# A change to a kernel

A Trainium2 kernel in Tile for eight cores. Each change is traced through the code before it is run; then its result is given, and at the end why.

## The inputs

From the reference program:

~~~python
D_MODEL = 1024
BATCH = 1
SEQ = 256
DEPTH = 2
CHUNK = 64
N_A = DEPTH // 2
N_B = DEPTH - N_A
D_FF = 2816
GMLP_WIDTH = 4 * D_MODEL
GMLP_HALF = GMLP_WIDTH // 2
GMLP_WINDOW = 128
GMLP_GROUPS = 8
GMLP_GROUP_DIM = GMLP_HALF // GMLP_GROUPS
N_HEADS = 16
HEAD_DIM = D_MODEL // N_HEADS
LEFT_CHUNKS = 8
BAND = (LEFT_CHUNKS + 1) * CHUNK
LEFT_PAD = LEFT_CHUNKS * CHUNK
MAX_REL = 4 * CHUNK
N_REL = (CHUNK - 1) + MAX_REL + 1
ALPHA = (2.0 * DEPTH) ** 0.25
BETA = (8.0 * DEPTH) ** -0.25
LN_EPS = 1e-5
N_MOD = 9
kernel_name = "hybrid_gmlp_yoco_chunk_attention_encoder"
_drawn_inputs = setup_float32
def setup_float32(seed: int = 0) -> dict:
    key = jax.random.key(0)
    ks = jax.random.split(key, 24)
    D = D_MODEL
    f32 = jnp.float32
    nrm = lambda k, shape: jax.random.normal(k, shape, dtype=f32)
    v_scale = jnp.concatenate([jnp.ones((D,), f32), jnp.full((D,), BETA, f32)])
    return {
        "x": nrm(ks[0], (BATCH, SEQ, D)),
        "c": nrm(ks[1], (BATCH, D)),
        "w_ada": nrm(ks[2], (DEPTH, D, N_MOD * D)) * (0.1 * D ** -0.5),
        "b_ada": nrm(ks[3], (DEPTH, N_MOD * D)) * 0.01,
        "ln_g": 1.0 + 0.01 * nrm(ks[4], (DEPTH, 3, D)),
        "ln_b": 0.01 * nrm(ks[5], (DEPTH, 3, D)),
        "ffn_gu": nrm(ks[6], (DEPTH, 2, D, 2 * D_FF)) * D ** -0.5,
        "ffn_down": nrm(ks[7], (DEPTH, 2, D_FF, D)) * (BETA * D_FF ** -0.5),
        "gmlp_w_in": nrm(ks[8], (N_A, D, GMLP_WIDTH)) * D ** -0.5,
        "gmlp_b_in": 0.01 * nrm(ks[9], (N_A, GMLP_WIDTH)),
        "gmlp_ln_g": 1.0 + 0.01 * nrm(ks[10], (N_A, GMLP_HALF)),
        "gmlp_ln_b": 0.01 * nrm(ks[11], (N_A, GMLP_HALF)),
        "gmlp_w_s": nrm(ks[12], (N_A, GMLP_GROUPS, GMLP_WINDOW, GMLP_WINDOW)) * (0.5 * GMLP_WINDOW ** -0.5),
        "gmlp_b_s": 1.0 + 0.01 * nrm(ks[13], (N_A, GMLP_GROUPS, GMLP_WINDOW)),
        "gmlp_w_out": nrm(ks[14], (N_A, GMLP_HALF, D)) * (BETA * GMLP_HALF ** -0.5),
        "w_ada_kv": nrm(ks[15], (D, 2 * D)) * (0.1 * D ** -0.5),
        "b_ada_kv": 0.01 * nrm(ks[16], (2 * D,)),
        "w_kv": nrm(ks[17], (D, 2 * D)) * D ** -0.5 * v_scale[None, :],
        "attn_w_q": nrm(ks[18], (N_B, D, D)) * D ** -0.5,
        "attn_rel_bias": 0.5 * nrm(ks[19], (N_B, N_HEADS, N_REL)),
        "attn_w_o": nrm(ks[20], (N_B, D, D)) * (BETA * D ** -0.5),
    }
def setup_float32(seed=0):
    import zlib
    import numpy as np
    out = dict(_drawn_inputs(seed))
    spreads = {}
    factors = {'b_ada': 8.0,
     'gmlp_b_in': 8.0,
     'gmlp_ln_g': 64.0,
     'gmlp_ln_b': 64.0,
     'gmlp_b_s': 54.774,
     'w_ada_kv': 5.077,
     'b_ada_kv': 27.216,
     'attn_rel_bias': 4.599}
    for name, (base, spread) in spreads.items():
        noise = np.random.default_rng([zlib.crc32(name.encode()), seed]).standard_normal(out[name].shape)
        drawn = base * np.exp(spread * noise) if base else spread * noise
        out[name] = __import__('jax').numpy.asarray(drawn.astype(out[name].dtype))
    for name, factor in factors.items():
        out[name] = (out[name] * factor).astype(out[name].dtype)
    return out
def setup_inputs():
    return {k: jnp.asarray(v).astype(jnp.bfloat16) for k, v in setup_float32(0).items()}
~~~

## The kernel

This version passes the check below. Parts that the changes do not touch are left out, as marked.

~~~python
import concourse.bass as bass
from concourse import mybir
F32 = mybir.dt.float32
F32R = mybir.dt.float32r
BF16 = mybir.dt.bfloat16
ALU = mybir.AluOpType
ACT = mybir.ActivationFunctionType
AX = mybir.AxisListType
C8 = ("core_a", "core_b", "hbm")
ALPHA = (2.0 * 2) ** 0.25
EPS = 1e-5
CS = (0, 128, 224)
FF = 352
ORDER = """
mod0 A:rstd,mm0,mm1,rbc,e0,e1,mm2 vec mA A:f0,f1,e2 sx0 A:f2 w4 vec2 own0 w2 rA1 g0 pa0 pb0 A:d01,d2,evac tx1 w5 mod1 sx1
B:rstd,mm0,mm1,rbc,e0,e1,mm2 late rA2 own1 B:f0,f1 A:res,sum B:e2,f2 A:zs B:d01,d2 A:z B:evac A:q lg:5 pg A:rstd,gv pg2
B:res,sum,zs mB gelu B:z,q A:gvst,gu B:rstd rB1 g1 A:gu2,gvar pa1 fo1.0 B:gv,gvst,gu lg:8 pb1 A:gvn B:gu2 A:gus fo1.1 rB2 B:gvar
A:gd,evac g2 B:gvn A:res,sum B:gus A:zs,z,q pa2 B:gd,evac,res A:rstd,mm0 lg:13 A:mm1,rbc silu B:sum A:e0,e1,mm2,f0 fo2.0 pb2 fo2.1
B:zs A:f1,e2 fo2.2 A:f2,d01 mC B:z,q A:d2,evac B:rstd rC1 rC2 B:mm0 A:res B:mm1,rbc A:sum B:e0 A:zs B:e1,mm2 g3 A:z,q B:f0,f1,e2
A:rstd,mm0 lg:18 B:f2,d01,d2 pa3 fo3.0 pb3 A:mm1 B:evac A:rbc B:res A:e0,e1,mm2 fo3.1 fo3.2 B:sum A:f0,f1 B:zs,z,q A:e2,f2,d01
B:rstd,mm0,mm1,rbc,e0,e1,mm2 pkv A:d2 B:f0 A:evac mD B:f1,e2,f2 kv0 kv1 rD1 rD2 B:d01,d2 A:res,sum B:evac,res g4 A:zs,z,q B:sum
exp B:zs A:rstd B:z,q A:aq lg:14 A:rbc B:rstd,aq A:aqf B:rbc pa4 fo4.0 pb4 A:as0 B:aqf A:as1,at0 B:as0,as1 A:at1,ao B:at0,at1
A:aoT B:ao A:ad,evac B:aoT,ad A:res B:evac,res A:sum g5 A:zs,z,q B:sum,zs A:rstd,mm0 lg:1 B:z,q pa5 B:rstd A:mm1 silu2 A:rbc B:mm0
A:e0,e1 B:mm1,rbc fo5.0 pb5 fo5.1 fo5.2 A:mm2,f0 B:e0,e1,mm2 A:f1,e2 B:f0,f1 A:f2 B:e2,f2 A:d01,d2,evac,res B:d01,d2,evac,res
A:sum,zs,z,q B:sum,zs,z,q A:rstd B:rstd A:out B:out
"""
def input_shard_spec():
    return {
        "ffn_down": (None, None, C8, None),
        "gmlp_ln_g": (None, C8),
        "gmlp_ln_b": (None, C8),
        "gmlp_w_s": (None, C8, None, None),
        "gmlp_b_s": (None, C8, None),
        "gmlp_w_out": (None, C8, None),
        "attn_w_q": (None, None, C8),
        "attn_rel_bias": (None, C8, None),
        "attn_w_o": (None, C8, None),
    }
def kernel(tc, ins, outs):
    nc = tc.nc
    out = outs[0]
    G = [list(range(8))]
    with tc.sbuf_pool(name="sb", bufs=1) as sb, tc.sbuf_pool(name="wk", bufs=1) as wk, tc.psum_pool(
        name="pa", bufs=5
    ) as pa, tc.psum_pool(name="pb", bufs=1) as pb:
        cnt = [0]
        def T(shape, dt, name="t"):
            cnt[0] += 1
            return sb.tile(shape, dt, name=f"{name}_{cnt[0]}")
        def R(shape, dt, slot):
            return sb.tile(shape, dt, name="slot_" + slot)
        def K(shape, dt, name, h="x"):
            return wk.tile(shape, dt, name=f"k_{name}_{h}")
        def P():
            return pa.tile([128, 512], F32, name="mm")
        def PS(h="x", shape=(128, 512), dt=F32):
            return pb.tile(list(shape), dt, name=f"st_{h}")
        queue, depth, holding = [], [4], [False]
        held, gate = [], []
        def dma(out, in_):
# ... lines 61 to 64 left out
            if gate:
                tc.add_manual_dep(
# ... lines 67 to 71 left out
            if len(queue) >= depth[0]:
                tc.add_manual_dep(
# ... lines 74 to 84 left out
        def small(out, in_):
            later.append((out, in_))
        def held_small(out, in_):
            held.append(lambda: nc.sync.dma_start(out=out, in_=in_))
        def rows(dst, r, ap, n):
            small(dst[r : r + n, :], ap.rearrange("(q p) -> q p", p=128))
        ones = T([128, 128], F32, "ones")
        nc.gpsimd.memset(ones[:], 1.0)
        identf = T([128, 128], F32, "identf")
        nc.gpsimd.affine_select(out=identf[:], in_=ones[:], pattern=[[-1, 128]], compare_op=ALU.is_equal, fill=0.0,
                                base=0, channel_multiplier=1)
        ident = T([128, 128], BF16, "ident")
        nc.vector.tensor_copy(ident[:], identf[:])
        identm = T([128, 128], BF16, "identm")
        nc.vector.tensor_scalar(identm[:], identf[:], -1.0 / 1024, None, ALU.mult)
        anti = T([128, 128], BF16, "anti")
# ... lines 101 to 105 left out
        on16 = T([128, 128], BF16, "on16")
        nc.vector.memset(on16[:], 1.0)
        mean16 = T([128, 1], BF16, "mean16")
# ... lines 109 to 112 left out
        RBT = {}
# ... lines 114 to 120 left out
        def table(func):
            nc.scalar.activation(dummy[:], nhalf[:], func)
        r1 = T([128, 128], BF16, "r1")
        r2 = T([128, 128], BF16, "r2")
        r3 = T([128, 128], BF16, "r3")
        xt = T([128, 2, 1024], BF16, "xt")
        def vec(eng, dst, r, ap, n):
            eng.dma_start(out=dst[r : r + n, :], in_=ap.rearrange("(q p) -> q p", p=128))
# ... lines 129 to 145 left out
        def load_gu(l, i):
            wg = R([128, 8, 2, FF], BF16, "gu00" if l + i == 2 else f"gu{l}{i}")
            src = ins["ffn_gu"][l, i].rearrange("(k p) n -> p k n", p=128)
            for k in range(0, 8, 2):
                for t in range(2):
                    dma(wg[:, k : k + 2, t, :], src[:, k : k + 2, bass.ds(pid * FF + t * 2816, FF)])
            return wg
        def load_dn(l, i):
            wd = R([128, 3, 1024], BF16, "dn00" if l + i == 2 else f"dn{l}{i}")
            dsrc = ins["ffn_down"][l, i]
            if l + i == 2:
                for q in range(2):
                    dma(wd[0:32, 2, q * 512 : (q + 1) * 512], zeros[0][0:32])
            else:
                nc.vector.memset(wd[0:32, 2, :], 0.0)
            for c in range(2):
                dma(wd[:, c, :], dsrc[c * 128 : c * 128 + 128])
            dma(wd[32:128, 2, :], dsrc[256:352])
            return wd
        WG, WD = {}, {}
# ... lines 166 to 173 left out
        w_in = T([128, 8, 2, 256], BF16, "win")
# ... lines 175 to 180 left out
        ws = T([128, 128], BF16, "ws")
# ... lines 182 to 204 left out
        w_kv = T([128, 8, 2, 128], BF16, "wkv")
# ... lines 206 to 209 left out
        w_q = T([128, 8, 128], BF16, "wq")
        for k in range(0, 8, 4):
            dma(w_q[:, k : k + 4], ins["attn_w_q"][0].rearrange("(k p) n -> p k n", p=128)[:, k : k + 4])
        rb = T([128, 2, 256], BF16, "rb")
# ... lines 214 to 220 left out
        WO = []
        def load_o():
            WO.append(R([128, 1, 1024], BF16, "ada0"))
            dma(WO[0][:, 0, :], ins["attn_w_o"][0])
# ... lines 225 to 227 left out
        def X(name, shape, dt):
            plan[name] = T(shape, dt, "rx")
# ... lines 230 to 248 left out
        ET = mybir.EngineType
        order = tc.manual_schedule(engines={ET.PE, ET.Activation, ET.DVE, ET.Pool, ET.SP})
        with tc.collective(replica_groups=G, shared_outs=[plan[n][:] for n in names], sems=len(names)) as cc, order:
            sem = dict(zip(names, cc.sems))
            def bcast(name, src):
                dst = plan[name]
                d = dst[:, :, 0 : src.shape[-1]]
                cc.remote_dma_broadcast_einops(d, src, remote_sem=sem[name], repeat="R p f -> S p R f")
                cc.wait_inc(sem[name], 16, acquire=[d])
                return dst
            def bias_column(name, key):
                nc.gpsimd.tensor_copy(plan[name][:, :, 128:129], B[key][:].unsqueeze(2))
            def a2a(name, src):
                dst = plan[name]
                cc.remote_dma_broadcast_einops(dst[:], src, remote_sem=sem[name], rearrange="R P S F -> S P R F")
                cc.wait_inc(sem[name], 16, acquire=[dst[:]])
                return dst
            pr = PS("x", (128, 128), BF16)
            nc.tensor.transpose(pr[:, 0:80], r1[0:80, :], ident[0:80, 0:80])
            ca = T([128, 8], BF16, "ca")
            nc.scalar.activation(ca[:], pr[:, 0:8], ACT.Silu)
            c1 = T([128, 72], F32, "c1")
            nc.vector.tensor_copy(c1[:], pr[:, 8:80])
# ... lines 272 to 274 left out
            def sum_x(h):
                nc.scalar.activation(junk[:], xt[:, h, :], ACT.Copy, scale=ALPHA / 8, accum_out=sx[:, h : h + 1])
# ... lines 277 to 279 left out
            def warm(n):
                scratch = PS() if n else None
                for _ in range(n):
                    nc.tensor.matmul(scratch[:], lhsT=ident[:], rhs=wsrc[:], start=True, stop=True)
            def filler():
                scratch = P()
                nc.tensor.matmul(scratch[:], lhsT=ident[:], rhs=wsrc[:], start=True, stop=True)
            def modmm(ps, o0, w, nq, q0=0):
                for q in range(nq):
                    for k in range(8):
                        nc.tensor.matmul(ps[:, o0 + q : o0 + q + 1], lhsT=w[:, k, (q0 + q) * 128 : (q0 + q + 1) * 128], rhs=ca[:, k : k + 1],
                                         start=k == 0, stop=k == 7)
            psx = []
            def transpose_x(h):
                ps = [pa.tile([128, 4, 128], BF16, name="mm") for _ in range(2)]
                for k in range(8):
                    nc.tensor.transpose(ps[k // 4][:, k % 4, :], xt[:, h, k * 128 : (k + 1) * 128], ident[:])
                psx.append(ps)
            xo = T([128, 2, 128], BF16, "xo")
            transpose_x(0)
            ps = PS()
# ... lines 301 to 310 left out
            def modulate(h):
                for k in range(4):
                    nc.vector.tensor_scalar(h0[h][:, k, :], psx[h][0][:, k, :], M0[:, 8 + k : 9 + k], M0[:, k : k + 1], ALU.mult, ALU.add)
                    c = 4 + k
                    nc.scalar.activation(h0[h][:, c, :], psx[h][1][:, k, :], ACT.Identity, scale=M0[:, 8 + c : 9 + c], bias=M0[:, c : c + 1])
            def own_x(h):
                nc.vector.tensor_copy(xo[:, h], xt[:, h, bass.ds(pidv * 128, 128)])
                p = PS()
                nc.tensor.matmul(p[:, 0:128], lhsT=xo[:, h, :], rhs=ident[:], start=True, stop=True)
                nc.scalar.activation(ax[h][:], p[:, 0:128], ACT.Copy, scale=ALPHA)
            MOD = T([128, 18, 8], F32, "MOD")
            cv = T([128, 128], F32, "cv")
            own = T([128, 12], F32, "own")
            ga16 = T([128, 6], BF16, "ga16")
            SB = T([128, 6], F32, "SB")
            lg = cv[:, 0:48].rearrange("p (n c) -> p n c", c=8)
            lb = cv[:, 48:96].rearrange("p (n c) -> p n c", c=8)
            A, B, GB = {}, {}, {}
            def vectors():
                pc = PS("x", (128, 2, 128), BF16)
                nc.tensor.transpose(pc[:, 0, 0:100], r3[0:100, :], ident[0:100, 0:100])
                nc.tensor.transpose(pc[:, 1, 0:104], r2[0:104, :], ident[0:104, 0:104])
                nc.vector.tensor_copy(cv[:, 0:100], pc[:, 0, 0:100])
                nc.vector.tensor_copy(c2[:], pc[:, 1, 0:104])
            def vectors2():
                nc.vector.tensor_copy(own[:], cv[:, 0:96].rearrange("p (m c) -> p m c", c=8)[:, :, bass.ds(pidv, 1)].rearrange("p m o -> p (m o)"))
                a5 = T([128, 1], F32, "A5")
                nc.vector.tensor_copy(a5[:], own[:, 5:6])
                A[5] = a5
                nc.vector.tensor_scalar(ga16[:], own[:, 0:6], ALPHA / 8, None, ALU.mult)
                lbs = T([128, 6], F32, "lbs")
                nc.vector.reduce_sum(lbs[:], lb, axis=AX.X)
                p = PS()
                nc.tensor.matmul(p[:, 0:6], lhsT=ones[:], rhs=lbs[:], start=True, stop=True)
                nc.vector.tensor_scalar(SB[:], p[:, 0:6], ALPHA / 8, None, ALU.mult)
                nc.vector.tensor_scalar(own[:], own[:], ALPHA, None, ALU.mult)
            def mods(group):
                w, q0, nq, cc_, c0, m0_ = {"A": (ada1, 0, 3, c1, 16, 0), "B": (ada1, 3, 4, c1, 40, 3), "C": (ada2, 0, 3, c2, 0, 9),
                                           "D": (ada2, 3, 6, c2, 24, 12)}[group]
                ps = PS()
                modmm(ps, 0, w[:].rearrange("p k q n -> p k (q n)"), nq, q0)
                ntot = nq
                if group == "B":
                    modmm(ps, 4, vkv, 2)
                    ntot = 6
                ms = T([128, ntot], F32, "ms")
                nc.vector.tensor_tensor(ms[:, 0:nq], ps[:, 0:nq], cc_[:, bass.ds(pidv * nq + c0, nq)], ALU.add)
                if group == "B":
                    nc.vector.tensor_tensor(ms[:, 4:6], ps[:, 4:6], c2[:, bass.ds(pidv * 2 + 88, 2)], ALU.add)
                r = bcast("mod" + group, ms[:])
                def rest(first=True, second=True):
                    if first:
                        receive()
                    if second:
                        derive()
                def receive():
                    nc.vector.tensor_copy(MOD[:, m0_ : m0_ + nq, :].rearrange("p m c -> p (m c)").rearrange("p (r q) -> p r q", r=8), r[:, :, 0:nq])
                    if group == "B":
                        nc.vector.tensor_copy(MOD[:, 7:9, :].rearrange("p m c -> p (m c)").rearrange("p (r q) -> p r q", r=8), r[:, :, 4:6])
                def derive():
                    cl = {"A": [(0, 0, 1)], "B": [(1, 1, 4), ("kv", 2, 7)], "C": [(2, 2, 9)], "D": [(3, 3, 12), (4, 4, 15)]}[group]
                    for key, n, j in cl:
                        a = T([128, 1], F32, "A")
                        b = T([128, 8], F32, "B")
                        b16 = T([128, 8], BF16, "B16")
                        nc.vector.scalar_tensor_tensor(a[:], MOD[:, j + 1, bass.ds(pidv, 1)], 1.0, lg[:, n, bass.ds(pidv, 1)], ALU.add, ALU.mult)
                        nc.vector.scalar_tensor_tensor(b[:], MOD[:, j + 1, :], 1.0, lb[:, n, :], ALU.add, ALU.mult)
                        nc.vector.tensor_tensor(b16[:], b[:], MOD[:, j, :], ALU.add)
                        A[key], B[key] = a, b16
                return rest
            later_part = {}
            def gates(n, nk, w):
# ... lines 383 to 387 left out
                GB[n] = gb
                pg = PS("x", (128, 8, 128), BF16)
                for k in range(8):
                    nc.tensor.transpose(pg[:, k, :], g16[:, k : k + 1].broadcast_to([128, 128]), ident[:])
                def part(q):
                    nc.scalar.activation(gb[:, q * 512 : (q + 1) * 512], pg[:, q * 4 : q * 4 + 4, :].rearrange("p a b -> p (a b)"), ACT.Copy)
                def fold(c):
                    t = w or WO[0]
                    nc.gpsimd.tensor_tensor(t[:, c, 512:1024], t[:, c, 512:1024], gb[:, 512:1024], ALU.mult)
                later_part[n] = part, fold
            def rstd(n, h, qr):
                v = K([128, 2], F32, "v1", h)
                nc.vector.reduce_sum(v[:], qr[:].rearrange("p r s -> p s r"), axis=AX.X)
                r = K([128, 1], F32, f"r{n % 2}", h)
                nc.gpsimd.tensor_tensor(r[:], v[:, 0:1], nhalf[:], ALU.pow)
                return r, v
            def start_st(n, h, r, v):
                st = K([128, 3], F32, "st3", h)
                nc.scalar.activation(st[:, 2:3], v[:, 1:2], ACT.Identity, scale=r[:], bias=SB[:, n : n + 1])
                return st
            def rstd_bc(n, h, r):
                pr = PS(h)
                nc.tensor.matmul(pr[:, 0:128], lhsT=r[:].bitcast(F32R).broadcast_to([128, 128]), rhs=identf[:].bitcast(F32R), start=True, stop=True)
                rbt = RBT[n % 2, h]
                nc.vector.tensor_copy(rbt[:, 0:128], pr[:, 0:128])
                return rbt
            def residual(n, h, z, rbt):
                xn = K([128, 128], F32, "xn", h)
                nc.vector.scalar_tensor_tensor(xn[:], z[:], own[:, n : n + 1], rbt[:, 0:128], ALU.mult, ALU.mult)
                nc.scalar.activation(ax[h][:], xn[:], ACT.Identity, bias=own[:, 6 + n : 7 + n])
            def down(pd, c, nk, lhs, rhs):
                for q in range(2):
                    nc.tensor.matmul(pd[q][:], lhsT=lhs, rhs=rhs(q), start=c == 0, stop=c == nk - 1)
            def finish(n, h, st, pd, post):
                ys = K([128, 8, 128], BF16, "ys", h)
                gb = GB[n]
                pv = [p[:].rearrange("p (a b) -> p a b", a=4) for p in pd]
                gv = gb[:].rearrange("p (a b) -> p a b", a=8)
                nc.vector.scalar_tensor_tensor(ys[:, 0:4], pv[0], 1.0, gv[:, 0:4], ALU.mult, ALU.mult, accum_out=st[:, 0:1])
                if n == 0:
                    nc.vector.scalar_tensor_tensor(ys[:, 4:8], pv[1], 1.0, gv[:, 4:8], ALU.mult, ALU.mult, accum_out=st[:, 1:2])
                else:
                    nc.scalar.activation(ys[:, 4:8], pv[1], ACT.Copy, accum_out=st[:, 1:2])
                sr = bcast(("s", n, h), st[:])
                yr = a2a(("y", n, h), ys[:])
                yield "evac"
                post()
                if n < 5:
                    bias_column(("z", n, h), n)
                if n == 2:
                    bias_column(("zk", h), "kv")
                yield "res"
                py = PS(h)
                nm = K([128, 1], BF16, "nm", h)
                with nc.allow_low_precision("mean"):
                    nc.vector.reduce_sum(nm[:], sr[:], axis=AX.XY)
                nc.tensor.matmul(py[:, 0:128], lhsT=identf[:].bitcast(F32R), rhs=ax[h][:].bitcast(F32R), start=True, stop=False)
                for r in range(8):
                    nc.tensor.matmul(py[:, 0:128], lhsT=yr[:, r, :], rhs=ident[:], start=False, stop=False)
                nc.tensor.matmul(py[:, 0:128], lhsT=nm[:].broadcast_to([128, 128]), rhs=identm[:], start=False, stop=True)
                yield "sum"
                zs = K([128, 128], BF16, "zs", h)
                nc.vector.tensor_scalar(zs[:], py[:, 0:128], A[n][:], None, ALU.mult)
                zr = bcast(("z", n, h), zs[:])
                yield "zs"
                z = K([128, 128], BF16, "z", h)
                nc.scalar.activation(z[:], py[:, 0:128], ACT.Copy)
                z2 = K([128, 128], BF16, "z2", h)
                nc.scalar.activation(z2[:], py[:, 0:128], ACT.Square)
                if n == 2:
                    zk = K([128, 128], BF16, "zk", h)
                    nc.vector.tensor_scalar(zk[:], py[:, 0:128], A["kv"][:], None, ALU.mult)
                pq = PS(h)
                nc.tensor.matmul(pq[:, 1:2], lhsT=z[:], rhs=ga16[:, n : n + 1], start=True, stop=True)
                nc.tensor.matmul(pq[:, 0:1], lhsT=z2[:], rhs=mean16[:], start=True, stop=True)
                yield "z"
                sq = K([128, 2], F32, "sq", h)
                nc.vector.tensor_tensor(sq[:], pq[:, 0:2], eps2[:], ALU.add)
                qr = bcast(("q", n, h), sq[:])
                if n == 2:
                    at["zk", h] = bcast(("zk", h), zk[:])
                yield "q"
                return z, zr, qr
            def ffn(n, l, i, h, z, zr, qr):
# ... lines 472 to 476 left out
                def mm(c):
                    pg = P()
                    w = 128 if n == 0 else 129
                    for t in range(2):
                        for k in range(8):
                            i = nc.tensor.matmul(pg[:, t * w : (t + 1) * w], lhsT=wg[:, k, t, CS[c] : CS[c] + 128], rhs=zr[:, k, 0:w],
                                             start=k == 0, stop=k == 7)
                    mark(i)
                    return pg
                sg, t2 = {}, {}
                def epi1(c, pg):
                    sg[c] = K([128, 128], F32, f"sg{c}", h)
                    if n == 0:
                        t2[c] = pg[:, 128:256]
                        nc.scalar.activation(sg[c][:], pg[:, 0:128], ACT.Silu)
                    else:
                        t = K([128, 2, 129], F32, f"t2{c}", h)
                        nc.vector.tensor_tensor(t[:], pg[:, 0:258].rearrange("p (a b) -> p a b", a=2),
                                                rbt[:].unsqueeze(1).broadcast_to([128, 2, 129]), ALU.mult)
                        nc.scalar.activation(sg[c][:], t[:, 0, 0:128], ACT.Silu, bias=t[:, 0, 128:129])
                        t2[c] = t
                def epi2(c):
                    if n == 0:
                        nc.vector.tensor_tensor(act[:, c, :], t2[c], sg[c][:], ALU.mult)
                    else:
                        nc.vector.scalar_tensor_tensor(act[:, c, :], t2[c][:, 1, 0:128], t2[c][:, 1, 128:129], sg[c][:], ALU.add, ALU.mult)
                def dn(c):
                    down(pd, c, 3, act[:, c, :], lambda q: wd[:, c, q * 512 : (q + 1) * 512])
# ... lines 505 to 540 left out
            def prep_gmlp():
                pt = PS("x", (128, 128), BF16)
                nc.tensor.transpose(pt[:], ws[:], ident[:])
                wsT = T([128, 128], BF16, "wsT")
                nc.vector.tensor_copy(wsT[:], pt[:])
                nc.vector.memset(wsT[64:128, 0:64], 0.0)
                gm["wsT"] = wsT
                ps = PS()
                nc.tensor.matmul(ps[:, 0:128], lhsT=on16[:], rhs=wsT[:], start=True, stop=True)
                E = T([128, 2, 128], F32, "E")
                for t in range(2):
                    nc.vector.scalar_tensor_tensor(E[:, t, :], ps[:, 0:128], cv[:, 98 + t : 99 + t], bsb[:], ALU.mult, ALU.add)
                gm["E"] = E
            def prep_gmlp2():
                Bb = B[0]
                pv = PS()
                for k in range(8):
                    nc.tensor.matmul(pv[:, 0:256], lhsT=Bb[:, k : k + 1].broadcast_to([128, 128]), rhs=w_in[:, k, 1, :], start=k == 0, stop=k == 7)
                bv = T([128, 256], F32, "bv")
                nc.vector.tensor_tensor(bv[:], pv[:, 0:256], binv[:], ALU.add)
                gm["bv"] = bv
            def gmlp(h, z, zr, qr):
                rr, v1 = rstd(0, h, qr)
                yield "rstd"
                pv = P()
                for k in range(8):
                    nc.tensor.matmul(pv[:, 0:256], lhsT=zr[:, k, 0:128], rhs=w_in[:, k, 1, :], start=k == 0, stop=k == 7)
                yield "gv"
                vb = K([128, 256], F32, "vb", h)
                nc.vector.scalar_tensor_tensor(vb[:], pv[:, 0:256], rr[:], gm["bv"][:], ALU.mult, ALU.add)
# ... lines 571 to 579 left out
                for t in range(2):
                    for k in range(8):
                        i = nc.tensor.matmul(pu[:, t * 129 : (t + 1) * 129], lhsT=w_in[:, k, 0, t * 128 : (t + 1) * 128], rhs=zr[:, k, 0:129],
                                         start=k == 0, stop=k == 7)
                mark(i)
                yield "gu"
                nc.vector.tensor_tensor(u[:], pu[:, 0:258].rearrange("p (a b) -> p a b", a=2), rbt[:].unsqueeze(1).broadcast_to([128, 2, 129]), ALU.mult)
                bu = K([128, 2], F32, "bu", h)
                nc.vector.tensor_tensor(bu[:], u[:, :, 128], c2[:, bass.ds(pidv * 2 + 72, 2)], ALU.add)
# ... lines 589 to 605 left out
                us = K([128, 2, 128], BF16, "us", h)
                pss = P()
                for t in range(2):
                    i = nc.tensor.matmul(pss[:, t * 128 : (t + 1) * 128], lhsT=vn[:, t * 128 : (t + 1) * 128], rhs=gm["wsT"][:], start=True, stop=True)
                mark(i)
                yield "gvn"
                s1 = K([128, 2, 128], F32, "s1", h)
                for t in range(2):
# ... lines 614 to 625 left out
            def prep_kv():
                Bb = B["kv"]
                ps = PS()
                for k in range(8):
                    nc.tensor.matmul(ps[:, 0:1], lhsT=w_kv[:, k, 1, :], rhs=Bb[:, k : k + 1], start=k == 0, stop=k == 7)
                bv = T([128, 1], F32, "bvv")
                nc.vector.tensor_copy(bv[:], ps[:, 0:1])
                at["bv"] = bv
            def kv(h):
                zr, rr, rbt = at["zk", h], at["r", h], at["rbt", h]
                pk = P()
                for k in range(8):
                    nc.tensor.matmul(pk[:, 0:129], lhsT=w_kv[:, k, 0, :], rhs=zr[:, k, 0:129], start=k == 0, stop=k == 7)
                for k in range(8):
                    nc.tensor.matmul(pk[:, 256:384], lhsT=zr[:, k, 0:128], rhs=w_kv[:, k, 1, :], start=k == 0, stop=k == 7)
                kk = K([128, 129], F32, "kk", h)
                nc.vector.tensor_tensor(kk[:], pk[:, 0:129], rbt[:], ALU.mult)
                nc.scalar.activation(kT[h][:], kk[:, 0:128], ACT.Identity, bias=kk[:, 128:129])
                nc.vector.tensor_scalar(vt[h][:], pk[:, 256:384], rr[:], None, ALU.mult)
            def attn(h, z, zr, qr):
                r, v = rstd(3, h, qr)
                yield "rstd"
                pq = P()
                for k in range(8):
                    i = nc.tensor.matmul(pq[:, 0:129], lhsT=w_q[:, k, :], rhs=zr[:, k, 0:129], start=k == 0, stop=k == 7)
                mark(i)
                yield "aq"
                rbt = rstd_bc(3, h, r)
                yield "rbc"
# ... lines 655 to 662 left out
                for e in range(2):
                    p = P()
                    es = slice(e * 64, e * 64 + 64)
                    for b in range(nb):
                        o = p[:, b * 128 : (b + 1) * 128]
                        d = h - b
                        nc.tensor.matmul(o, lhsT=rb[:, e, d * 128 : (d + 1) * 128], rhs=anti[:], start=True, stop=False)
                        nc.tensor.matmul(o, lhsT=q[es, :], rhs=kT[b][es, :], start=False, stop=True)
                    mx = K([128, 1], F32, f"mx{e}", h)
                    nc.vector.reduce_max(mx[:], p[:, 0 : nb * 128], axis=AX.X, negate=True)
                    pr = K([128, 256], BF16, f"p{e}", h)
                    sme = K([128, 1], F32, f"sm{e}", h)
# ... lines 675 to 679 left out
                for e in range(2):
                    t = K([128, 2, 128], BF16, f"pT{e}", h)
                    pp = pa.tile([128, nb, 128], BF16, name="mm")
                    for b in range(nb):
                        nc.tensor.transpose(pp[:, b, :], pe[e][:, b * 128 : (b + 1) * 128], ident[:])
                    nc.vector.tensor_copy(t[:, 0:nb, :], pp[:])
                    nc.vector.reciprocal(sm[e][:], sm[e][:])
                    pT.append(t)
                    yield f"at{e}"
                po = PS(h)
                for e in range(2):
                    es = slice(e * 64, e * 64 + 64)
                    for b in range(nb):
                        nc.tensor.matmul(po[:, es], lhsT=pT[e][:, b, :], rhs=vt[b][:, es], start=b == 0, stop=b == nb - 1)
                o = K([128, 128], BF16, "o", h)
                for e in range(2):
                    es = slice(e * 64, e * 64 + 64)
                    nc.vector.tensor_scalar(o[:, es], po[:, es], sm[e][:], None, ALU.mult)
                yield "ao"
                pt = PS(h, (128, 128), BF16)
                nc.tensor.transpose(pt[:], o[:], ident[:])
                oT = K([128, 128], BF16, "oT", h)
                nc.vector.tensor_scalar(oT[:], pt[:], at["bv"][:], None, ALU.add)
                yield "aoT"
                pd = [P(), P()]
# ... lines 705 to 707 left out
            def final(h, z, zr, qr):
                r, v = rstd(5, h, qr)
                yield "rstd"
                pf = [pa.tile([128, 4, 128], BF16, name="mm") for _ in range(2)]
                for k in range(8):
                    nc.tensor.transpose(pf[k // 4][:, k % 4, :], zr[:, k, 0:128], ident[:])
                o = K([128, 1024], BF16, "out", h)
                pv = [p[:].rearrange("p a b -> p (a b)") for p in pf]
                nc.vector.scalar_tensor_tensor(o[:, 0:512], pv[0], r[:], bb[:, 0:512], ALU.mult, ALU.add)
                nc.sync.dma_start(out=out[0, h * 128 : (h + 1) * 128, 0:512], in_=o[:, 0:512])
# ... lines 718 to 722 left out
            def stream(h):
                s = yield from ffn(0, 0, 0, h, None, h0[h], None)
                s = yield from gmlp(h, *s)
                s = yield from ffn(2, 0, 1, h, *s)
                s = yield from ffn(3, 1, 0, h, *s)
                s = yield from attn(h, *s)
                s = yield from ffn(5, 1, 1, h, *s)
                yield from final(h, *s)
            def load(n):
                holding[0], depth[0] = False, 99
                for _ in range(n):
                    held.pop(0)()
                holding[0] = True
            def mark(ins):
                at["pe"] = ins
            S = [stream(0), stream(1)]
            rest = {}
            def m(g):
                rest[g] = mods(g)
# ... lines 742 to 782 left out
            for token in ORDER.split():
                head, _, until = token.partition(":")
                if head in ("ld", "lg"):
                    if head == "lg":
                        gate.append(at["pe"])
# ... lines 788 to 803 left out
~~~

## The check

Each version is built for the chip and then run in the instruction-level simulator with its race detector on. The run must end, and the outputs must be finite and agree with the reference within bounds. A version can fail by a data race, a semaphore race, a deadlock, NaN or inf, wrong values, a read of memory that it has not written, or a refusal by the build. The simulator fills memory that was never written with NaN and refuses most reads of bytes that still belong to an earlier tile. Tile gives a tile its slot at its first write; tiles of one tag take their slots in the order in which the code first writes them, while other ready work may be reordered; a deadlock over slots is found when the kernel is built.

## Change 1, to the kernel above

~~~diff
--- before.py
+++ after.py
@@ -13,16 +13,17 @@
 FF = 352
 ORDER = """
 mod0 A:rstd,mm0,mm1,rbc,e0,e1,mm2 vec mA A:f0,f1,e2 sx0 A:f2 w4 vec2 own0 w2 rA1 g0 pa0 pb0 A:d01,d2,evac tx1 w5 mod1 sx1
-B:rstd,mm0,mm1,rbc,e0,e1,mm2 late rA2 own1 B:f0,f1 A:res,sum B:e2,f2 A:zs B:d01,d2 A:z B:evac A:q lg:5 pg A:rstd,gv pg2
-B:res,sum,zs mB gelu B:z,q A:gvst,gu B:rstd rB1 g1 A:gu2,gvar pa1 fo1.0 B:gv,gvst,gu lg:8 pb1 A:gvn B:gu2 A:gus fo1.1 rB2 B:gvar
-A:gd,evac g2 B:gvn A:res,sum B:gus A:zs,z,q pa2 B:gd,evac,res A:rstd,mm0 lg:13 A:mm1,rbc silu B:sum A:e0,e1,mm2,f0 fo2.0 pb2 fo2.1
-B:zs A:f1,e2 fo2.2 A:f2,d01 mC B:z,q A:d2,evac B:rstd rC1 rC2 B:mm0 A:res B:mm1,rbc A:sum B:e0 A:zs B:e1,mm2 g3 A:z,q B:f0,f1,e2
-A:rstd,mm0 lg:18 B:f2,d01,d2 pa3 fo3.0 pb3 A:mm1 B:evac A:rbc B:res A:e0,e1,mm2 fo3.1 fo3.2 B:sum A:f0,f1 B:zs,z,q A:e2,f2,d01
-B:rstd,mm0,mm1,rbc,e0,e1,mm2 pkv A:d2 B:f0 A:evac mD B:f1,e2,f2 kv0 kv1 rD1 rD2 B:d01,d2 A:res,sum B:evac,res g4 A:zs,z,q B:sum
-exp B:zs A:rstd B:z,q A:aq lg:14 A:rbc B:rstd,aq A:aqf B:rbc pa4 fo4.0 pb4 A:as0 B:aqf A:as1,at0 B:as0,as1 A:at1,ao B:at0,at1
-A:aoT B:ao A:ad,evac B:aoT,ad A:res B:evac,res A:sum g5 A:zs,z,q B:sum,zs A:rstd,mm0 lg:1 B:z,q pa5 B:rstd A:mm1 silu2 A:rbc B:mm0
-A:e0,e1 B:mm1,rbc fo5.0 pb5 fo5.1 fo5.2 A:mm2,f0 B:e0,e1,mm2 A:f1,e2 B:f0,f1 A:f2 B:e2,f2 A:d01,d2,evac,res B:d01,d2,evac,res
-A:sum,zs,z,q B:sum,zs,z,q A:rstd B:rstd A:out B:out
+B:rstd,mm0,mm1,rbc,e0,e1,mm2 late rA2 own1 B:f0,f1 A:res,sum B:e2,f2 A:zs B:d01,d2 A:z B:evac A:q lg:2 lg:2 gelu pg A:rstd,gv
+B:res,sum,zs pg2 B:z,q lg:2 A:gvst,gu,gu2 lg:2 B:rstd mB lg:2 lg:1 A:gvar B:gv,gvst lg:2 lg:2 lg:2 B:gu rB1 g1 A:gvn pa1 fo1.0 pb1
+B:gu2,gvar lg:2 lg:2 A:gus B:gvn fo1.1 rB2 silu B:gus A:gd,evac,res lg:2 B:gd,evac,res A:sum,zs,z g2 A:q B:sum,zs lg:2
+A:rstd,mm0,mm1 lg:1 lg:2 lg:2 lg:2 lg:2 B:z,q,rstd pa2 fo2.0 pb2 fo2.1 A:rbc,e0,e1 B:mm0,mm1,rbc,e0,e1 A:mm2,f0 B:mm2,f0,f1,e2
+A:f1 fo2.2 mC B:f2 A:e2 lg:2 B:d01,d2,evac A:f2 rC1 rC2 A:d01,d2 B:res g3 A:evac,res B:sum,zs,z lg:2 pa3 A:sum B:q,rstd,mm0
+A:zs,z,q B:mm1 fo3.0 B:rbc,e0 pb3 B:e1,mm2,f0,f1 A:rstd,mm0 fo3.1 fo3.2 pkv A:mm1,rbc lg:6 lg:1 mD A:e0,e1,mm2 B:e2 A:f0 lg:2 lg:2
+A:f1,e2,f2 B:f2 kv0 kv1 A:d01 rD1 A:d2 rD2 A:evac,res B:d01,d2,evac,res A:sum,zs,z B:sum A:q B:zs,z A:rstd g4 pa4 exp B:q,rstd
+lg:2 lg:2 A:aq,rbc,aqf B:aq lg:3 B:rbc A:as0 fo4.0 A:as1 B:aqf lg:2 A:at0,at1 pb4 B:as0,as1 A:ao,aoT B:at0,at1 A:ad B:ao A:evac
+B:aoT A:res B:ad,evac,res A:sum g5 lg:1 A:zs,z,q pa5 B:sum,zs A:rstd,mm0 silu2 B:z,q,rstd A:mm1,rbc fo5.0 pb5 fo5.1 A:e0,e1
+B:mm0,mm1,rbc A:mm2,f0,f1 B:e0 A:e2 fo5.2 B:e1,mm2,f0 A:f2,d01 B:f1,e2,f2 A:d2,evac,res B:d01,d2,evac,res A:sum,zs,z,q
+B:sum,zs,z,q A:rstd B:rstd A:out B:out
 """
 def input_shard_spec():
     return {
@@ -250,6 +251,9 @@
         order = tc.manual_schedule(engines={ET.PE, ET.Activation, ET.DVE, ET.Pool, ET.SP})
         with tc.collective(replica_groups=G, shared_outs=[plan[n][:] for n in names], sems=len(names)) as cc, order:
             sem = dict(zip(names, cc.sems))
+            last = [None]
+            def PE(op, *args, **kw):
+                last[0] = getattr(nc.tensor, op)(*args, **kw)
             def bcast(name, src):
                 dst = plan[name]
                 d = dst[:, :, 0 : src.shape[-1]]
@@ -264,7 +268,7 @@
                 cc.wait_inc(sem[name], 16, acquire=[dst[:]])
                 return dst
             pr = PS("x", (128, 128), BF16)
-            nc.tensor.transpose(pr[:, 0:80], r1[0:80, :], ident[0:80, 0:80])
+            PE("transpose", pr[:, 0:80], r1[0:80, :], ident[0:80, 0:80])
             ca = T([128, 8], BF16, "ca")
             nc.scalar.activation(ca[:], pr[:, 0:8], ACT.Silu)
             c1 = T([128, 72], F32, "c1")
@@ -280,20 +284,20 @@
             def warm(n):
                 scratch = PS() if n else None
                 for _ in range(n):
-                    nc.tensor.matmul(scratch[:], lhsT=ident[:], rhs=wsrc[:], start=True, stop=True)
+                    PE("matmul", scratch[:], lhsT=ident[:], rhs=wsrc[:], start=True, stop=True)
             def filler():
                 scratch = P()
-                nc.tensor.matmul(scratch[:], lhsT=ident[:], rhs=wsrc[:], start=True, stop=True)
+                PE("matmul", scratch[:], lhsT=ident[:], rhs=wsrc[:], start=True, stop=True)
             def modmm(ps, o0, w, nq, q0=0):
                 for q in range(nq):
                     for k in range(8):
-                        nc.tensor.matmul(ps[:, o0 + q : o0 + q + 1], lhsT=w[:, k, (q0 + q) * 128 : (q0 + q + 1) * 128], rhs=ca[:, k : k + 1],
+                        PE("matmul", ps[:, o0 + q : o0 + q + 1], lhsT=w[:, k, (q0 + q) * 128 : (q0 + q + 1) * 128], rhs=ca[:, k : k + 1],
                                          start=k == 0, stop=k == 7)
             psx = []
             def transpose_x(h):
                 ps = [pa.tile([128, 4, 128], BF16, name="mm") for _ in range(2)]
                 for k in range(8):
-                    nc.tensor.transpose(ps[k // 4][:, k % 4, :], xt[:, h, k * 128 : (k + 1) * 128], ident[:])
+                    PE("transpose", ps[k // 4][:, k % 4, :], xt[:, h, k * 128 : (k + 1) * 128], ident[:])
                 psx.append(ps)
             xo = T([128, 2, 128], BF16, "xo")
             transpose_x(0)
@@ -316,7 +320,7 @@
             def own_x(h):
                 nc.vector.tensor_copy(xo[:, h], xt[:, h, bass.ds(pidv * 128, 128)])
                 p = PS()
-                nc.tensor.matmul(p[:, 0:128], lhsT=xo[:, h, :], rhs=ident[:], start=True, stop=True)
+                PE("matmul", p[:, 0:128], lhsT=xo[:, h, :], rhs=ident[:], start=True, stop=True)
                 nc.scalar.activation(ax[h][:], p[:, 0:128], ACT.Copy, scale=ALPHA)
             MOD = T([128, 18, 8], F32, "MOD")
             cv = T([128, 128], F32, "cv")
@@ -328,8 +332,8 @@
             A, B, GB = {}, {}, {}
             def vectors():
                 pc = PS("x", (128, 2, 128), BF16)
-                nc.tensor.transpose(pc[:, 0, 0:100], r3[0:100, :], ident[0:100, 0:100])
-                nc.tensor.transpose(pc[:, 1, 0:104], r2[0:104, :], ident[0:104, 0:104])
+                PE("transpose", pc[:, 0, 0:100], r3[0:100, :], ident[0:100, 0:100])
+                PE("transpose", pc[:, 1, 0:104], r2[0:104, :], ident[0:104, 0:104])
                 nc.vector.tensor_copy(cv[:, 0:100], pc[:, 0, 0:100])
                 nc.vector.tensor_copy(c2[:], pc[:, 1, 0:104])
             def vectors2():
@@ -341,7 +345,7 @@
                 lbs = T([128, 6], F32, "lbs")
                 nc.vector.reduce_sum(lbs[:], lb, axis=AX.X)
                 p = PS()
-                nc.tensor.matmul(p[:, 0:6], lhsT=ones[:], rhs=lbs[:], start=True, stop=True)
+                PE("matmul", p[:, 0:6], lhsT=ones[:], rhs=lbs[:], start=True, stop=True)
                 nc.vector.tensor_scalar(SB[:], p[:, 0:6], ALPHA / 8, None, ALU.mult)
                 nc.vector.tensor_scalar(own[:], own[:], ALPHA, None, ALU.mult)
             def mods(group):
@@ -388,7 +392,7 @@
                 GB[n] = gb
                 pg = PS("x", (128, 8, 128), BF16)
                 for k in range(8):
-                    nc.tensor.transpose(pg[:, k, :], g16[:, k : k + 1].broadcast_to([128, 128]), ident[:])
+                    PE("transpose", pg[:, k, :], g16[:, k : k + 1].broadcast_to([128, 128]), ident[:])
                 def part(q):
                     nc.scalar.activation(gb[:, q * 512 : (q + 1) * 512], pg[:, q * 4 : q * 4 + 4, :].rearrange("p a b -> p (a b)"), ACT.Copy)
                 def fold(c):
@@ -407,7 +411,7 @@
                 return st
             def rstd_bc(n, h, r):
                 pr = PS(h)
-                nc.tensor.matmul(pr[:, 0:128], lhsT=r[:].bitcast(F32R).broadcast_to([128, 128]), rhs=identf[:].bitcast(F32R), start=True, stop=True)
+                PE("matmul", pr[:, 0:128], lhsT=r[:].bitcast(F32R).broadcast_to([128, 128]), rhs=identf[:].bitcast(F32R), start=True, stop=True)
                 rbt = RBT[n % 2, h]
                 nc.vector.tensor_copy(rbt[:, 0:128], pr[:, 0:128])
                 return rbt
@@ -417,7 +421,7 @@
                 nc.scalar.activation(ax[h][:], xn[:], ACT.Identity, bias=own[:, 6 + n : 7 + n])
             def down(pd, c, nk, lhs, rhs):
                 for q in range(2):
-                    nc.tensor.matmul(pd[q][:], lhsT=lhs, rhs=rhs(q), start=c == 0, stop=c == nk - 1)
+                    PE("matmul", pd[q][:], lhsT=lhs, rhs=rhs(q), start=c == 0, stop=c == nk - 1)
             def finish(n, h, st, pd, post):
                 ys = K([128, 8, 128], BF16, "ys", h)
                 gb = GB[n]
@@ -441,10 +445,10 @@
                 nm = K([128, 1], BF16, "nm", h)
                 with nc.allow_low_precision("mean"):
                     nc.vector.reduce_sum(nm[:], sr[:], axis=AX.XY)
-                nc.tensor.matmul(py[:, 0:128], lhsT=identf[:].bitcast(F32R), rhs=ax[h][:].bitcast(F32R), start=True, stop=False)
+                PE("matmul", py[:, 0:128], lhsT=identf[:].bitcast(F32R), rhs=ax[h][:].bitcast(F32R), start=True, stop=False)
                 for r in range(8):
-                    nc.tensor.matmul(py[:, 0:128], lhsT=yr[:, r, :], rhs=ident[:], start=False, stop=False)
-                nc.tensor.matmul(py[:, 0:128], lhsT=nm[:].broadcast_to([128, 128]), rhs=identm[:], start=False, stop=True)
+                    PE("matmul", py[:, 0:128], lhsT=yr[:, r, :], rhs=ident[:], start=False, stop=False)
+                PE("matmul", py[:, 0:128], lhsT=nm[:].broadcast_to([128, 128]), rhs=identm[:], start=False, stop=True)
                 yield "sum"
                 zs = K([128, 128], BF16, "zs", h)
                 nc.vector.tensor_scalar(zs[:], py[:, 0:128], A[n][:], None, ALU.mult)
@@ -458,8 +462,8 @@
                     zk = K([128, 128], BF16, "zk", h)
                     nc.vector.tensor_scalar(zk[:], py[:, 0:128], A["kv"][:], None, ALU.mult)
                 pq = PS(h)
-                nc.tensor.matmul(pq[:, 1:2], lhsT=z[:], rhs=ga16[:, n : n + 1], start=True, stop=True)
-                nc.tensor.matmul(pq[:, 0:1], lhsT=z2[:], rhs=mean16[:], start=True, stop=True)
+                PE("matmul", pq[:, 1:2], lhsT=z[:], rhs=ga16[:, n : n + 1], start=True, stop=True)
+                PE("matmul", pq[:, 0:1], lhsT=z2[:], rhs=mean16[:], start=True, stop=True)
                 yield "z"
                 sq = K([128, 2], F32, "sq", h)
                 nc.vector.tensor_tensor(sq[:], pq[:, 0:2], eps2[:], ALU.add)
@@ -479,9 +483,8 @@
                     w = 128 if n == 0 else 129
                     for t in range(2):
                         for k in range(8):
-                            i = nc.tensor.matmul(pg[:, t * w : (t + 1) * w], lhsT=wg[:, k, t, CS[c] : CS[c] + 128], rhs=zr[:, k, 0:w],
+                            PE("matmul", pg[:, t * w : (t + 1) * w], lhsT=wg[:, k, t, CS[c] : CS[c] + 128], rhs=zr[:, k, 0:w],
                                              start=k == 0, stop=k == 7)
-                    mark(i)
                     return pg
                 sg, t2 = {}, {}
                 def epi1(c, pg):
@@ -540,13 +543,13 @@
             gm = {}
             def prep_gmlp():
                 pt = PS("x", (128, 128), BF16)
-                nc.tensor.transpose(pt[:], ws[:], ident[:])
+                PE("transpose", pt[:], ws[:], ident[:])
                 wsT = T([128, 128], BF16, "wsT")
                 nc.vector.tensor_copy(wsT[:], pt[:])
                 nc.vector.memset(wsT[64:128, 0:64], 0.0)
                 gm["wsT"] = wsT
                 ps = PS()
-                nc.tensor.matmul(ps[:, 0:128], lhsT=on16[:], rhs=wsT[:], start=True, stop=True)
+                PE("matmul", ps[:, 0:128], lhsT=on16[:], rhs=wsT[:], start=True, stop=True)
                 E = T([128, 2, 128], F32, "E")
                 for t in range(2):
                     nc.vector.scalar_tensor_tensor(E[:, t, :], ps[:, 0:128], cv[:, 98 + t : 99 + t], bsb[:], ALU.mult, ALU.add)
@@ -555,7 +558,7 @@
                 Bb = B[0]
                 pv = PS()
                 for k in range(8):
-                    nc.tensor.matmul(pv[:, 0:256], lhsT=Bb[:, k : k + 1].broadcast_to([128, 128]), rhs=w_in[:, k, 1, :], start=k == 0, stop=k == 7)
+                    PE("matmul", pv[:, 0:256], lhsT=Bb[:, k : k + 1].broadcast_to([128, 128]), rhs=w_in[:, k, 1, :], start=k == 0, stop=k == 7)
                 bv = T([128, 256], F32, "bv")
                 nc.vector.tensor_tensor(bv[:], pv[:, 0:256], binv[:], ALU.add)
                 gm["bv"] = bv
@@ -564,7 +567,7 @@
                 yield "rstd"
                 pv = P()
                 for k in range(8):
-                    nc.tensor.matmul(pv[:, 0:256], lhsT=zr[:, k, 0:128], rhs=w_in[:, k, 1, :], start=k == 0, stop=k == 7)
+                    PE("matmul", pv[:, 0:256], lhsT=zr[:, k, 0:128], rhs=w_in[:, k, 1, :], start=k == 0, stop=k == 7)
                 yield "gv"
                 vb = K([128, 256], F32, "vb", h)
                 nc.vector.scalar_tensor_tensor(vb[:], pv[:, 0:256], rr[:], gm["bv"][:], ALU.mult, ALU.add)
@@ -579,9 +582,8 @@
                 pu = P()
                 for t in range(2):
                     for k in range(8):
-                        i = nc.tensor.matmul(pu[:, t * 129 : (t + 1) * 129], lhsT=w_in[:, k, 0, t * 128 : (t + 1) * 128], rhs=zr[:, k, 0:129],
+                        PE("matmul", pu[:, t * 129 : (t + 1) * 129], lhsT=w_in[:, k, 0, t * 128 : (t + 1) * 128], rhs=zr[:, k, 0:129],
                                          start=k == 0, stop=k == 7)
-                mark(i)
                 yield "gu"
                 nc.vector.tensor_tensor(u[:], pu[:, 0:258].rearrange("p (a b) -> p a b", a=2), rbt[:].unsqueeze(1).broadcast_to([128, 2, 129]), ALU.mult)
                 bu = K([128, 2], F32, "bu", h)
@@ -606,8 +608,7 @@
                 us = K([128, 2, 128], BF16, "us", h)
                 pss = P()
                 for t in range(2):
-                    i = nc.tensor.matmul(pss[:, t * 128 : (t + 1) * 128], lhsT=vn[:, t * 128 : (t + 1) * 128], rhs=gm["wsT"][:], start=True, stop=True)
-                mark(i)
+                    PE("matmul", pss[:, t * 128 : (t + 1) * 128], lhsT=vn[:, t * 128 : (t + 1) * 128], rhs=gm["wsT"][:], start=True, stop=True)
                 yield "gvn"
                 s1 = K([128, 2, 128], F32, "s1", h)
                 for t in range(2):
@@ -627,7 +628,7 @@
                 Bb = B["kv"]
                 ps = PS()
                 for k in range(8):
-                    nc.tensor.matmul(ps[:, 0:1], lhsT=w_kv[:, k, 1, :], rhs=Bb[:, k : k + 1], start=k == 0, stop=k == 7)
+                    PE("matmul", ps[:, 0:1], lhsT=w_kv[:, k, 1, :], rhs=Bb[:, k : k + 1], start=k == 0, stop=k == 7)
                 bv = T([128, 1], F32, "bvv")
                 nc.vector.tensor_copy(bv[:], ps[:, 0:1])
                 at["bv"] = bv
@@ -635,9 +636,9 @@
                 zr, rr, rbt = at["zk", h], at["r", h], at["rbt", h]
                 pk = P()
                 for k in range(8):
-                    nc.tensor.matmul(pk[:, 0:129], lhsT=w_kv[:, k, 0, :], rhs=zr[:, k, 0:129], start=k == 0, stop=k == 7)
+                    PE("matmul", pk[:, 0:129], lhsT=w_kv[:, k, 0, :], rhs=zr[:, k, 0:129], start=k == 0, stop=k == 7)
                 for k in range(8):
-                    nc.tensor.matmul(pk[:, 256:384], lhsT=zr[:, k, 0:128], rhs=w_kv[:, k, 1, :], start=k == 0, stop=k == 7)
+                    PE("matmul", pk[:, 256:384], lhsT=zr[:, k, 0:128], rhs=w_kv[:, k, 1, :], start=k == 0, stop=k == 7)
                 kk = K([128, 129], F32, "kk", h)
                 nc.vector.tensor_tensor(kk[:], pk[:, 0:129], rbt[:], ALU.mult)
                 nc.scalar.activation(kT[h][:], kk[:, 0:128], ACT.Identity, bias=kk[:, 128:129])
@@ -647,8 +648,7 @@
                 yield "rstd"
                 pq = P()
                 for k in range(8):
-                    i = nc.tensor.matmul(pq[:, 0:129], lhsT=w_q[:, k, :], rhs=zr[:, k, 0:129], start=k == 0, stop=k == 7)
-                mark(i)
+                    PE("matmul", pq[:, 0:129], lhsT=w_q[:, k, :], rhs=zr[:, k, 0:129], start=k == 0, stop=k == 7)
                 yield "aq"
                 rbt = rstd_bc(3, h, r)
                 yield "rbc"
@@ -666,8 +666,8 @@
                     for b in range(nb):
                         o = p[:, b * 128 : (b + 1) * 128]
                         d = h - b
-                        nc.tensor.matmul(o, lhsT=rb[:, e, d * 128 : (d + 1) * 128], rhs=anti[:], start=True, stop=False)
-                        nc.tensor.matmul(o, lhsT=q[es, :], rhs=kT[b][es, :], start=False, stop=True)
+                        PE("matmul", o, lhsT=rb[:, e, d * 128 : (d + 1) * 128], rhs=anti[:], start=True, stop=False)
+                        PE("matmul", o, lhsT=q[es, :], rhs=kT[b][es, :], start=False, stop=True)
                     mx = K([128, 1], F32, f"mx{e}", h)
                     nc.vector.reduce_max(mx[:], p[:, 0 : nb * 128], axis=AX.X, negate=True)
                     pr = K([128, 256], BF16, f"p{e}", h)
@@ -681,7 +681,7 @@
                     t = K([128, 2, 128], BF16, f"pT{e}", h)
                     pp = pa.tile([128, nb, 128], BF16, name="mm")
                     for b in range(nb):
-                        nc.tensor.transpose(pp[:, b, :], pe[e][:, b * 128 : (b + 1) * 128], ident[:])
+                        PE("transpose", pp[:, b, :], pe[e][:, b * 128 : (b + 1) * 128], ident[:])
                     nc.vector.tensor_copy(t[:, 0:nb, :], pp[:])
                     nc.vector.reciprocal(sm[e][:], sm[e][:])
                     pT.append(t)
@@ -690,14 +690,14 @@
                 for e in range(2):
                     es = slice(e * 64, e * 64 + 64)
                     for b in range(nb):
-                        nc.tensor.matmul(po[:, es], lhsT=pT[e][:, b, :], rhs=vt[b][:, es], start=b == 0, stop=b == nb - 1)
+                        PE("matmul", po[:, es], lhsT=pT[e][:, b, :], rhs=vt[b][:, es], start=b == 0, stop=b == nb - 1)
                 o = K([128, 128], BF16, "o", h)
                 for e in range(2):
                     es = slice(e * 64, e * 64 + 64)
                     nc.vector.tensor_scalar(o[:, es], po[:, es], sm[e][:], None, ALU.mult)
                 yield "ao"
                 pt = PS(h, (128, 128), BF16)
-                nc.tensor.transpose(pt[:], o[:], ident[:])
+                PE("transpose", pt[:], o[:], ident[:])
                 oT = K([128, 128], BF16, "oT", h)
                 nc.vector.tensor_scalar(oT[:], pt[:], at["bv"][:], None, ALU.add)
                 yield "aoT"
@@ -710,7 +710,7 @@
                 yield "rstd"
                 pf = [pa.tile([128, 4, 128], BF16, name="mm") for _ in range(2)]
                 for k in range(8):
-                    nc.tensor.transpose(pf[k // 4][:, k % 4, :], zr[:, k, 0:128], ident[:])
+                    PE("transpose", pf[k // 4][:, k % 4, :], zr[:, k, 0:128], ident[:])
                 o = K([128, 1024], BF16, "out", h)
                 pv = [p[:].rearrange("p a b -> p (a b)") for p in pf]
                 nc.vector.scalar_tensor_tensor(o[:, 0:512], pv[0], r[:], bb[:, 0:512], ALU.mult, ALU.add)
@@ -733,8 +733,6 @@
                 for _ in range(n):
                     held.pop(0)()
                 holding[0] = True
-            def mark(ins):
-                at["pe"] = ins
             S = [stream(0), stream(1)]
             rest = {}
             def m(g):
@@ -784,7 +782,7 @@
                 head, _, until = token.partition(":")
                 if head in ("ld", "lg"):
                     if head == "lg":
-                        gate.append(at["pe"])
+                        gate.append(last[0])
                     load(int(until))
                     continue
                 if head in ("A", "B"):
~~~

### Trace

**Step 1, hunks in order.**
- ORDER: lines 2 to 11 are rewritten. Emission order of both streams, tables, gates, folds and `lg` loads changes. This touches tags `mm` (5 banks), `st_x`, `st_0`, `st_1`, the per-stream `k_*` tags, RBT and the held loads.
- `last` and `PE(op, ...)`: a new wrapper that stores the instruction returned and itself returns nothing.
- Every printed `nc.tensor.matmul` or `transpose` becomes `PE(...)` with the same operands.
- `mark` and its calls go. `gate.append(at["pe"])` becomes `gate.append(last[0])`.

**Step 2, wrapper.** Is any return value of a replaced call still needed? The four `i = ...; mark(i)` sites (ffn, gu, gvn, aq) lose both halves, and no other printed site binds a result. `PE` is defined inside the `with` before its first use, `PE("transpose", pr[:, 0:80], ...)`. `ET.PE` is an attribute and `pe[e]` is lower case, so neither collides. `last[0]` is non-None long before the first `lg`. Start and stop flags are untouched.

**Step 3, token sequences.** A generator asked for steps out of order would break the stream. A from line 2: res,sum,zs,z,q,rstd,gv | gvst,gu,gu2 | gvar | gvn | gus | gd,evac,res | sum,zs,z | q. The middle trip, n=2: rstd,mm0,mm1 | rbc,e0,e1 | mm2,f0 | f1 | e2 | f2 | d01,d2 | evac,res. Last trip, n=5: rstd,mm0 | mm1,rbc | e0,e1 | mm2,f0,f1 | e2 | f2,d01 | d2,evac,res, then sum to out. B gives the same succession, for example n=3: mm0 | mm1 | rbc,e0 | e1,mm2,f0,f1 | e2 | f2 | d01,d2,evac,res. Both equal the old per-stream succession, so no step is lost or doubled.

**Step 4, `st_x`, one bank.** `pg` of `gates` lives from gN until the later of paN and pbN. Any other `PS("x")` emitted between would wait on an ACT instruction that stands later in the fixed order.
- g1 to pb1: A:gvn, fo1.0. `pss = P()` is another tag.
- g2 to pb2: A:q, B:sum,zs, loads, A:rstd,mm0,mm1, B:z,q,rstd. These use `PS(h)` or `P()`.
- g3 to pb3: ffn steps only. mC stands before g3, and pkv and mD after pb3.
- g4 to pb4: attention steps lie inside. The printed ones use `P()`, `PS(h)` and `pa.tile`. Part of attn is left out, and no printed line there takes `st_x`.
- g5 to pb5: ffn steps only.

pg, pg2 and mB each read their tile in the same token, before g1. No cycle is found.

**Step 5, `mm`, five banks.** Does a sixth tile start while five still await readers?
- gMLP: B's `pu` and A's `pss` make two; A:gd adds two only after B:gus has run.
- n=2: A mm0,mm1 are two and fall at e0,e1; B the same; A and B mm2 are two; d01 takes two for B after A:e2, released at B:evac before A:d01.
- n=3: B's mm2 plus A's mm0 and mm1 are three.
- Attention: two `pq`, with score, transpose or `pd` tiles beyond, below five.
- n=5: B's mm0,mm1 plus A:mm2 are three; later A's `pd` pair plus B's mm2 are three.

The peak stays under five. `PS(h)` tiles follow each stream's own unchanged order: `py` is last read in z before `pq` is written.

**Step 6, who writes A, B, MOD and gb first.** `B[n]` is read by `bias_column` in the res step.
- n=1: rB2 precedes A:gd,evac,res. It also gives B["kv"].
- n=2: rC2 precedes B:res and A:res.
- n=3: rD2 precedes A:evac,res.
- pg2 reads B[0] after rA2.

Gates: g1 and g2 follow rB1, g3 follows rC1, g4 and g5 follow rD1. The folds follow paN in the same pa, fo, pb order as before. fo2.2 precedes B:d01, fo3.2 precedes A:d01, fo4.0 precedes A:ad, and fo5.2 precedes A's d01. If all gates shared one gb buffer (those lines are left out), each paN would still follow both evacs of n−1; for instance A:evac of n=2 comes before pa3.

**Step 7, K/V.** kv0 and kv1 read `at["zk", h]`, `at["r", h]` and `at["rbt", h]`. Both streams' n=3 rbc stand before kv0, and both attn steps after kv1. B:as0 therefore finds both kT and vt written.

**Step 8, held loads.** `held.pop(0)` needs exactly the available items. Old: 5+8+13+18+14+1 = 59. New cumulative: 4 before pg, 17 before g1, 25 before A:mm0 of n=2, 34 before pa2, 38 before pa3, 45 before mD, 49 before kv0, 53 before A:aq, 56 before as0, 58 before pb4, 59. The totals agree.

Does a consumer overtake its load? Old n=2 mm0 ran at 13, new 25; n=3 mm0 at 26, new 38; n=5 mm0 at 58, new 59. Four places are thinner: pg and gv 4 against 5, fo3 and pkv 38 against 44, as0 and fo4.0 56 against 58. The list order is left out, so these cannot be closed. The steps do fit the printed counts: 44 then one fits `load_o`, four pairs fit the eight DMAs of `load_gu(1,1)`, and 3+2 fit the five of its `load_dn`. Under that reading WO is item 45, before fo4.0.

**Step 9, gates and slots.** `last[0]` is always an instruction already emitted, so a load waiting on it adds no backward edge. After g5, `lg:1` gates on a transpose rather than a matmul; the Trainium skill (TensorE, PE-mode transpose) describes that as a MATMUL in transpose mode, and MATMULs complete in program order. The handle comes from the same builder. Printed slot reuse is `gu00`, `dn00` and `ada0`; the n=0 readers of the first two are emitted in lines 1 and 2, well before the late loads.

**Step 10, collectives.** Each name keeps its own semaphore with `wait_inc(sem[name], 16, ...)`. All cores emit the same order, and sends precede their readers.

**Step 11, forecast.** No printed line yields a cycle, stale read or lost step. The riskiest new access is fo4.0 and pkv reading weights after fewer popped loads; a fault at pkv would be an unwritten read. Only the fit of the counts supports it, not a visible line. A pass is expected.

Verdict before the run: it passes the check (chance of passing: 82 in 100).

### Result

The version passed the check.

## Why change 1 passed

A near version read memory that it had not written, or went out of bounds:

~~~text
concourse.bass_interp.WorkerFailure: Worker process crashed during simulation: 1 (exit code 1), 2 (exit code 1), 3 (exit code 1), 4 (exit code 1), 5 (exit code 1), 6 (exit code 1), 7 (exit code 1), 8 (exit code 1)
Worker 1 raised RuntimeError: Attempt to read data for psum tensor mm_325 (id: 6) accessed memory that's uninitialized
(The other workers' errors are in this exception's `raised`, and on stderr.)
~~~

From that version to this one (the hunks that bear on the fault; one other is left out):

~~~diff
--- before.py
+++ after.py
@@ -486,5 +486,5 @@
                             PE("matmul", pg[:, t * w : (t + 1) * w], lhsT=wg[:, k, t, CS[c] : CS[c] + 128], rhs=zr[:, k, 0:w],
                                              start=k == 0, stop=k == 7)
-                        return pg
+                    return pg
                 sg, t2 = {}, {}
                 def epi1(c, pg):
~~~

The place most easily broken is the removal of `mark(i)` in `mm(c)`, directly above `return pg`. The line that keeps it right is `return pg` at the level of `for t in range(2):`, after both loops. Trip t=0 writes `pg[:, 0:w]` and t=1 writes `pg[:, w : 2w]`, each with 8 matmuls over k, so all 16 run before any epilogue.

In the near version the return stands one level deeper, inside the `t` loop. `mm` then leaves after t=0, with 8 matmuls, and the up half is never written: columns 128 to 255 for n=0, 129 to 257 otherwise.

The message says that psum tensor `mm_325` is read uninitialized. `mm` is the name `P()` gives, so this fits `pg`. The reader is likely `epi2` for n=0, through `t2[c] = pg[:, 128:256]`; the message names no instruction.

The rule comes from the message and the check: PSUM that was not written may as a rule not be read. On a chip, the Trainium skill's PSUM page says data persists across executes, so stale bytes would enter the product there (not run).

Per-stream step order, the 59 popped loads and each first write of `A`, `B` and `gb` remain consistent with their readers in the new ORDER.

The trace in hindsight. The forecast was right, resting on steps 3 to 7. Step 2 covered the `mark(i)` sites but never checked where `return pg` stands, the place the near version breaks.

Step 8 is false at "Four places are thinner": it names six, and pg2 (4 against 5), n=2 A:mm1 (25 against 26), n=3 B:mm1 (38 against 44) and B:aq (53 against 58) are thinner too. Step 4 is false at "g5 to pb5: ffn steps only": A:zs,z,q and B:sum,zs,z,q of the attention's finish lie there, on `PS(h)`.

Step 8's item order, step 6's shared `gb` and step 4's unprinted attn lines rested on left-out lines. The pass settles that no weight is read before its load in this order.

To carry over. When a call is deleted directly above a `return` in a loop nest, check that the return still stands outside every loop whose trips fill the returned tile, and list the columns each trip writes against those the epilogue reads.
